# A change to a kernel

A Trainium2 kernel in Tile for eight cores. Each change is traced through the code before it is run; then its result is given, and at the end why.

## The inputs

From the reference program:

~~~python
D_MODEL = 2048
BATCH = 1
SEQ = 256
DEPTH = 2
HEAD_DIM = 128
MIX_WIDTH = D_MODEL
ATTN_HEADS = (MIX_WIDTH // 2) // HEAD_DIM
ATTN_WIDTH = ATTN_HEADS * HEAD_DIM
GMLP_WIDTH = MIX_WIDTH - ATTN_WIDTH
GMLP_GROUPS = 8
GMLP_GROUP_DIM = GMLP_WIDTH // GMLP_GROUPS
CHUNK = 128
DILATED_BRANCHES = ((128, 1), (512, 4), (2048, 16))
ROPE_THETA = 10000.0
D_FF = 4 * D_MODEL
NORM_EPS = 1e-6
LN_EPS = 1e-5
IN_WIDTH = 3 * ATTN_WIDTH + 2 * GMLP_WIDTH
kernel_name = "hybrid_dilated_attn_gmlp_trunk"
_drawn_inputs = setup_float32
def setup_float32(seed: int = 0) -> dict:
    key = jax.random.key(0)
    ks = jax.random.split(key, 13)
    f32 = jnp.float32
    nrm = lambda k, shape, s: jax.random.normal(k, shape, f32) * s
    return {
        "x": nrm(ks[0], (BATCH, SEQ, D_MODEL), 1.0),
        "norm1_g": 1.0 + nrm(ks[1], (DEPTH, D_MODEL), 0.02),
        "w_in": nrm(ks[2], (DEPTH, D_MODEL, IN_WIDTH), D_MODEL ** -0.5),
        "gmlp_ln_g": 1.0 + nrm(ks[3], (DEPTH, GMLP_GROUPS, GMLP_GROUP_DIM), 0.02),
        "gmlp_ln_b": nrm(ks[4], (DEPTH, GMLP_GROUPS, GMLP_GROUP_DIM), 0.02),
        "w_spatial": nrm(ks[5], (DEPTH, GMLP_GROUPS, CHUNK, CHUNK), CHUNK ** -0.5),
        "b_spatial": 1.0 + nrm(ks[6], (DEPTH, GMLP_GROUPS, CHUNK), 0.1),
        "w_out": nrm(ks[7], (DEPTH, MIX_WIDTH, D_MODEL), MIX_WIDTH ** -0.5),
        "norm2_g": 1.0 + nrm(ks[8], (DEPTH, D_MODEL), 0.02),
        "w_up": nrm(ks[9], (DEPTH, D_MODEL, D_FF), D_MODEL ** -0.5),
        "w_down": nrm(ks[10], (DEPTH, D_FF, D_MODEL), D_FF ** -0.5),
        "final_g": 1.0 + nrm(ks[11], (D_MODEL,), 0.02),
    }
def setup_float32(seed=0):
    import zlib
    import numpy as np
    out = dict(_drawn_inputs(seed))
    spreads = {}
    factors = {'norm1_g': 3.218, 'gmlp_ln_g': 7.991, 'gmlp_ln_b': 8.0, 'final_g': 8.41, 'norm2_g': 8.0}
    for name, (base, spread) in spreads.items():
        noise = np.random.default_rng([zlib.crc32(name.encode()), seed]).standard_normal(out[name].shape)
        drawn = base * np.exp(spread * noise) if base else spread * noise
        out[name] = __import__('jax').numpy.asarray(drawn.astype(out[name].dtype))
    for name, factor in factors.items():
        out[name] = (out[name] * factor).astype(out[name].dtype)
    return out
def setup_inputs():
    return {k: jnp.asarray(v).astype(jnp.bfloat16) for k, v in setup_float32(0).items()}
~~~

## The kernel

This version passes the check below.

~~~python
import numpy as np
import concourse.bass as bass
from contextlib import ExitStack
from concourse import mybir
A3 = ("core_a", "core_b", "hbm")
G = [list(range(8))]
AF = mybir.ActivationFunctionType
ALU = mybir.AluOpType
AX = mybir.AxisListType
ET = mybir.EngineType
BF = mybir.dt.bfloat16
F32 = mybir.dt.float32
D = 2048
T = 128
NBUF = 38
MM = 0.066
DEPTH = 3
AGL = 2.4
GC = 0.7978845608028654
def input_shard_spec():
    return {
        "norm2_g": (None, A3),
        "final_g": (A3,),
        "gmlp_ln_g": (None, A3, None),
        "gmlp_ln_b": (None, A3, None),
        "w_spatial": (None, A3, None, None),
        "b_spatial": (None, A3, None),
        "w_in": (None, None, A3),
        "w_out": (None, None, A3),
        "w_up": (None, None, A3),
    }
def _tables():
    import ml_dtypes
    bf = ml_dtypes.bfloat16
    i = np.arange(256)[:, None]
    j = np.arange(256)[None, :]
    dist = i - j
    ok = dist >= 0
    c = (ok & (dist <= 128)).astype(np.float64) + (ok & (dist % 4 == 0)) + (ok & (dist % 16 == 0))
    ln = np.where(c > 0, np.log(np.maximum(c, 1)), -1e30).astype(np.float32)
    hi = ln.astype(bf)
    lo = np.where(c > 0, ln - hi.astype(np.float32), 0).astype(bf)
    mask = np.concatenate([hi[:128, :128], lo[:128, :128], hi[128:], lo[128:]], axis=1)
    ident = np.eye(128, dtype=np.float32)
    rt = np.zeros((128, 128), np.float32)
    for m in range(64):
        rt[m + 64, m] = -1.0
    for m in range(64, 128):
        rt[m - 64, m] = 1.0
    triu = np.triu(np.ones((128, 128), np.float32))
    inv = 10000.0 ** (-np.arange(64) / 64.0)
    ang = np.arange(256)[None, :] * inv[:, None]
    sc = 128 ** -0.25
    cs = np.concatenate([np.concatenate([np.cos(ang)] * 2, 0), np.concatenate([np.sin(ang)] * 2, 0)], axis=1) * sc
    return ident.astype(bf), np.concatenate([rt, triu], axis=1).astype(bf), mask, cs.astype(np.float32)
def _depth(k):
    return 2 if k[0] in ("up", "dn") and k[1] == 1 else 3
class Op:
    __slots__ = ("eng", "dur", "rd", "wr", "tok", "fn", "prio", "net")
    def __init__(self, eng, dur, fn, rd=(), wr=(), tok=(), prio=1, net=None):
        self.eng, self.dur, self.fn = eng, dur, fn
        self.rd, self.wr, self.tok, self.prio, self.net = list(rd), list(wr), list(tok), prio, net
def _aps(xs):
    return [x.tensor.name for x in xs if hasattr(x, "tensor")]
WEIGHT = (0.0, 0.1, 0.2, 0.2, 0.3, 0.5, 1.5)
class Sched:
    def __init__(self, loads, emit_load, nslots):
        self.loads, self.emit_load = loads, emit_load
        self.nxt = 0
        self.free = {p: [0.0] * n for p, n in nslots.items()}
        self.uses = {k: u for k, p, u, c in loads}
        self.pool = {k: p for k, p, u, c in loads}
        self.T = {}
        self.clk = {e: 0.0 for e in ("PE", "DVE", "ACT", "POOL", "DMA", "SP")}
        self.fin = []
        self.pend = []
        self.threads = []
        self.now = 0.0
    def issue_time(self):
        k, p, u, c = self.loads[self.nxt]
        if not self.free[p]:
            return None
        t = max(self.clk["SP"], min(self.free[p]))
        d = _depth(k)
        if len(self.fin) >= d:
            t = max(t, self.fin[-d] + 0.1)
        return t
    def pump(self, now, force=False):
        while self.nxt < len(self.loads):
            t = self.issue_time()
            if t is None or (t > now and not force):
                return
            force = False
            k, p, u, c = self.loads[self.nxt]
            self.free[p].remove(min(self.free[p]))
            self.emit_load(k)
            self.clk["SP"] = t + 0.4
            self.pend.append((t + 1.2, k, c, self.nxt))
            self.fin.append(0.0)
            self.place()
            self.nxt += 1
    def place(self, upto=None):
        clk = self.clk["DMA"]
        rest = []
        for p in self.pend:
            enq, k, c, i = p
            st = max(clk, enq)
            clk = st + c
            self.fin[i] = clk + 0.2
            self.T[k] = clk + 0.4
            if upto is not None and enq <= upto:
                self.clk["DMA"] = clk
            else:
                rest.append(p)
        self.pend = rest
    def done(self, k):
        self.uses[k] -= 1
        if self.uses[k] == 0:
            self.free[self.pool[k]].append(self.clk["PE"] + 0.1)
    def spawn(self, g, h):
        try:
            self.threads.append([g, next(g), h])
        except StopIteration:
            pass
    def run(self):
        while self.threads:
            best = None
            for e in self.threads:
                o = e[1]
                t = self.clk[o.eng]
                ok = True
                for k in o.rd:
                    v = self.T.get(k)
                    if v is None:
                        if isinstance(k, tuple):
                            ok = False
                            break
                        continue
                    t = max(t, v)
                if not ok:
                    continue
                key = t + WEIGHT[o.prio] + 0.1 * e[2]
                if best is None or key < best[0]:
                    best = (key, e, t)
            if best is None:
                n0 = self.nxt
                self.pump(self.now, force=True)
                assert self.nxt > n0, "no runnable thread"
                continue
            if self.nxt < len(self.loads):
                it = self.issue_time()
                if it is not None and it <= best[2]:
                    self.pump(best[2])
                    continue
            _, e, st = best
            o = e[1]
            o.fn()
            self.now = max(self.now, st)
            end = st + o.dur
            self.clk[o.eng] = end
            for k in o.wr:
                self.T[k] = end + 0.17
            for k in o.tok:
                self.T[k] = end + 0.17
            if o.net is not None:
                key, c = o.net
                self.place(end + 0.45)
                d0 = max(self.clk["DMA"], end + 0.45)
                self.clk["DMA"] = d0 + c
                self.T[key] = d0 + c + 0.3
                self.place()
            try:
                e[1] = next(e[0])
            except StopIteration:
                self.threads.remove(e)
def kernel(tc, ins, outs):
    nc = tc.nc
    out = outs[0]
    c1, c2, cm, ccs = _tables()
    d_id = nc.inline_tensor(c1, name="k_ident")
    d_km = nc.inline_tensor(np.concatenate([c2, cm], axis=1), name="k_km")
    d_cs = nc.inline_tensor(ccs, name="k_cs")
    pid = nc.partition_id()
    with ExitStack() as st:
        cp = st.enter_context(tc.sbuf_pool(name="const", bufs=1))
        rp = st.enter_context(tc.sbuf_pool(name="recv", bufs=1))
        wip = st.enter_context(tc.sbuf_pool(name="wi", bufs=8))
        wp = st.enter_context(tc.sbuf_pool(name="wts", bufs=NBUF))
        sp = st.enter_context(tc.sbuf_pool(name="work", bufs=1))
        pp = st.enter_context(tc.psum_pool(name="ps", bufs=2))
        src = {}
        loads = []
        def add(key, ap, pool, uses, cost):
            src[key] = ap
            loads.append((key, pool, uses, cost))
        for c in range(2):
            add(("x", 0, c), ins["x"][0, 0:T, c * 1024:(c + 1) * 1024], "w", 1, 0.8)
            if c == 0:
                add(("k", "ident"), None, "c", 1, 0.2)
        for l in range(2):
            vin = ins["w_in"][l].rearrange("(R m p) n -> p R m n", R=8, m=2, p=128)
            for r in range(8):
                add(("in", l, r), vin[:, r, :, :], "wi", 2, 1.0)
            if l == 0:
                for c in range(2):
                    add(("x", 1, c), ins["x"][0, T:2 * T, c * 1024:(c + 1) * 1024], "w", 1, 0.8)
                for n_, c_ in (("cst", 0.8), ("km", 0.8), ("wsp", 0.35), ("bsp", 0.35), ("xt", 0.4)):
                    add(("k", n_), None, "c", 1, c_)
            else:
                add(("k", "fg"), None, "c", 1, 0.2)
            vo = ins["w_out"][l].rearrange("(kt p) n -> p kt n", p=128)
            for kq in range(4):
                add(("out", l, kq), vo[:, kq * 4:kq * 4 + 4, :], "w", 2, 0.86)
            vu = ins["w_up"][l].rearrange("(R m p) n -> p m R n", R=8, m=2, p=128)
            for m in range(2):
                for r in range(8):
                    add(("up", l, m, r), vu[:, m, r, :], "w", 2, 0.86)
            if l == 0:
                vd = ins["w_down"][0][bass.ds(pid * 1024, 1024), :].rearrange("(kt p) (hf n) -> p kt hf n", p=128, hf=2)
                for hf in range(2):
                    for kt in range(8):
                        add(("dn", 0, kt, "w", hf), vd[:, kt, hf, :], "w", 2, 0.86)
            else:
                vd = ins["w_down"][1].rearrange("(R kt p) (c n) -> p R kt c n", R=8, p=128, c=8)
                for kt in range(8):
                    for g in range(2):
                        add(("dn", 1, kt, g), vd[:, g * 4:g * 4 + 4, kt, bass.ds(pid, 1), :], "w", 2, 0.86)
        wt = {}
        consts = {}
        dmas = []
        def emit_load(key):
            if key[0] == "k":
                o_, i_ = consts[key[1]]
                wt[key] = o_
                throttled(key, o_, i_, key[1] not in ("cst", "km"))
                return
            nm = "w_" + "_".join(map(str, key))
            if key[0] == "in":
                t = wip.tile([128, 2, 640], BF, name=nm, tag="wi")
                v = t[:]
            else:
                t = wp.tile([128, 1024], BF, name=nm, tag="w")
                v = t[:].rearrange("p (a b) -> p a b", a=4) if key[0] == "out" or key[:2] == ("dn", 1) else t[:]
            if key[:2] == ("dn", 1):
                throttled(key, v.unsqueeze(2), src[key])
            else:
                throttled(key, v, src[key])
            wt[key] = v
        def throttled(key, o_, i_, small=False):
            ins_ = nc.sync.dma_start(out=o_, in_=i_).ins
            dp = _depth(key)
            if len(dmas) >= dp and not small:
                tc.add_manual_dep(ins_, dmas[-dp].name,
                                  mybir.DependencyInfo(mybir.DependencyClass.Sync, mybir.DependencyReason.DATA), reason="throttle")
            if not small:
                dmas.append(ins_)
        S = Sched(loads, emit_load, {"w": NBUF, "wi": 8, "c": 99})
        st.enter_context(tc.manual_schedule())
        xt = cp.tile([128, 2, 256], BF, name="xt")
        km = cp.tile([128, 1024], BF, name="km")
        cst = cp.tile([128, 2, 256], F32, name="cst")
        wsp = cp.tile([128, 2, 128], BF, name="wsp")
        bsp = cp.tile([128, 2, 128], BF, name="bsp")
        fg = cp.tile([128, 256], BF, name="fg")
        ident = cp.tile([128, 128], BF, name="ident")
        xo = ins["x"][0].rearrange("(h p) (c f) -> p h c f", p=128, c=8)
        consts.update({
            "ident": (ident[:], d_id[:, :]),
            "km": (km[:], d_km[:, :]),
            "xt": (xt[:].unsqueeze(2), xo[:, :, bass.ds(pid, 1), :]),
            "wsp": (wsp[:], ins["w_spatial"][:, 0, :, :].rearrange("l t s -> t l s")),
            "cst": (cst[:], d_cs[:, :].rearrange("p (a t) -> p a t", a=2)),
            "bsp": (bsp[:], ins["b_spatial"][:, 0, :].partition_broadcast(128)),
            "fg": (fg[:], ins["final_g"][:].partition_broadcast(128)),
        })
        mk = km[:, 256:1024]
        rows0 = cp.tile([16, 128], BF, name="rows0")
        nc.scalar.dma_start(out=rows0[:], in_=ins["norm1_g"][0].rearrange("(k p) -> k p", p=128))
        nc.scalar.preload_act_table(AF.Exp)
        S.clk["SP"] = 1.0
        S.pump(1.5)
        rows = cp.tile([10, 128], BF, name="rows")
        n1 = ins["norm1_g"][1].rearrange("(c m p) -> m c p", c=8, m=2)
        nc.gpsimd.dma_start(out=rows[0:2, :].unsqueeze(1), in_=n1[:, bass.ds(pid, 1), :])
        nc.gpsimd.dma_start(out=rows[2:6, :], in_=ins["norm2_g"][:, :].rearrange("l (m p) -> (l m) p", p=128))
        nc.gpsimd.dma_start(out=rows[6:8, :], in_=ins["gmlp_ln_g"][:, 0, :])
        nc.gpsimd.dma_start(out=rows[8:10, :], in_=ins["gmlp_ln_b"][:, 0, :])
        rT = km[:, 0:128]
        triu = km[:, 128:256]
        warm = cp.tile([128, 512], BF, name="warm")
        nc.vector.memset(warm[:], 0.0)
        onesb = cp.tile([128, 128], BF, name="onesb")
        nc.vector.memset(onesb[:], 1.0)
        dinv = cp.tile([8, 1], F32, name="dinv")
        nc.vector.memset(dinv[:], 1.0 / D)
        mhalf = cp.tile([128, 1], F32, name="mhalf")
        nc.vector.memset(mhalf[:], -0.5)
        snds = []
        for h in range(2):
            s_ = cp.tile([128, 8, T], BF, name=f"snd{h}")
            nc.vector.memset(s_[:], 0.0)
            snds.append(s_)
        sndd = [[snds[h], cp.tile([128, 8, T], BF, name=f"sndd{h}")] for h in range(2)]
        ac_slot = [nc.snap((pid * 5 + i) & 7, engines=[ET.Activation], min_val=0, max_val=7) for i in range(5)]
        rs_ = lambda t: ((pid + 8 * t) * 13) >> 6
        pe_r = {t: nc.snap(rs_(t), engines=[ET.PE], min_val=0, max_val=7) for t in (0, 1, 2, 4)}
        dv_slot = nc.snap((pid * 5 + 3) & 7, engines=[ET.DVE], min_val=0, max_val=7)
        dv_r = {t: nc.snap(rs_(t), engines=[ET.DVE], min_val=0, max_val=7) for t in (0, 1, 3)}
        B_ = {}
        for h in range(2):
            B_[("ys", h)] = rp.tile([128, 8, 2], F32, name=f"r_ys{h}")
            for m in range(2):
                B_[("xi", h, m)] = rp.tile([128, 8, T], BF, name=f"r_xi{h}{m}")
                B_[("x2", h, m)] = rp.tile([128, 8, T], BF, name=f"r_x2{h}{m}")
                B_[("dn", h, m)] = rp.tile([128, 8, T], BF, name=f"r_dn{h}{m}")
            for n in ("gm", "at", "z", "h7"):
                B_[(n, h)] = rp.tile([128, 8, T], BF, name=f"r_{n}{h}")
            B_[("s1", h)] = rp.tile([8, T], F32, name=f"r_s1{h}")
            B_[("s2", h)] = rp.tile([8, T], F32, name=f"r_s2{h}")
        R = {}
        for l in range(2):
            for h in range(2):
                for m in range(2):
                    R[("x2", l, h, m)] = B_[("x2", h, m)][:]
                    if l == 0:
                        R[("dn", l, h, m)] = B_[("dn", h, m)][:]
                for n in ("gm", "at", "z", "s2"):
                    R[(n, l, h)] = B_[(n, h)][:]
        for h in range(2):
            for m in range(2):
                R[("xi", 1, h, m)] = B_[("xi", h, m)][:]
                R[("y", h, m)] = B_[("x2", h, m)][:]
            for kt, b in enumerate((("z", h), ("at", h), ("gm", h), ("dn", h, 0), ("dn", h, 1), ("xi", h, 0), ("xi", h, 1), ("h7", h))):
                R[("hr", h, kt)] = B_[b][:]
            R[("s1", 1, h)] = B_[("s1", h)][:]
            R[("ys", h)] = B_[("ys", h)][:]
        keys = list(R)
        cc = st.enter_context(tc.collective(replica_groups=G, shared_outs=[t[:] for t in B_.values()], sems=len(keys)))
        sems = {k: cc.sems[i] for i, k in enumerate(keys)}
        def send(key, s, a2a=False, small=False):
            dst = R[key]
            if a2a:
                cc.remote_dma_broadcast_einops(dst, s, remote_sem=sems[key], rearrange="R p S f -> S p R f")
            elif small:
                cc.remote_dma_broadcast_einops(dst, s, remote_sem=sems[key], repeat="R p f -> S (R p) f")
            else:
                cc.remote_dma_broadcast_einops(dst, s, remote_sem=sems[key], repeat="R p f -> S p R f")
            cc.wait_inc(sems[key], 16, acquire=[dst])
        def Sd(key, s_, a2a=False, small=False):
            return Op("POOL", 0.1, lambda: send(key, s_, a2a, small and key[0] != "ys"), _aps([s_]), (), (), 0, (key, 0.03 if small else 0.75))
        def _cost(o_, ins_, ptr):
            n = o_.free_size()
            psum = any("PSUM" in str(i_.space) for i_ in ins_ if hasattr(i_, "tensor"))
            return n, psum
        def V(m, o_, *ar, c=None, rd=(), tok=(), prio=1, **kw):
            al = [x for x in list(ar) + list(kw.values()) if hasattr(x, "tensor")]
            n, psum = _cost(o_, al, 0)
            if c is None:
                c = 0.07 + n / 960 + (0.06 if any(x.free_size() == 1 for x in al[1:]) else 0)
            wr = [o_] + ([kw["accum_out"]] if "accum_out" in kw else [])
            return Op("DVE", c, lambda: getattr(nc.vector, m)(o_, *ar, **kw), _aps(al) + list(rd), _aps(wr), tok, prio)
        def A(o_, i_, f_, rd=(), tok=(), prio=1, **kw):
            al = [i_] + [x for x in kw.values() if hasattr(x, "tensor")]
            c = (0.055 if "PSUM" in str(i_.space) else 0.095) + i_.free_size() * 0.00084
            c += (0.09 if "accum_out" in kw else 0) + (0.09 if any(hasattr(x, "tensor") and k != "accum_out" for k, x in kw.items()) else 0)
            wr = [o_] + ([kw["accum_out"]] if "accum_out" in kw else [])
            return Op("ACT", c, lambda: nc.scalar.activation(o_, i_, f_, **kw), _aps(al) + list(rd), _aps(wr), tok, prio)
        def A2(c, *a_, **k_):
            o = A(*a_, **k_)
            o.dur = c
            return o
        def Pw(o_, prio=0):
            return Op("POOL", 0.66, lambda: nc.gpsimd.tensor_tensor(o_, o_, mhalf[:], ALU.pow), _aps([o_]), _aps([o_]), (), prio)
        def Pe(dur, fn, rd=(), wr=(), tok=(), prio=1):
            r_ = [x if isinstance(x, tuple) else x.tensor.name for x in rd]
            return Op("PE", dur, fn, r_, _aps(wr), tok, prio)
        def mm_ps(h, name):
            return pp.tile([128, 512], F32, name=name, tag=f"mm{h}")
        def sm_ps(h, name, dt=F32, g="A"):
            return pp.tile([128, 512 if dt == F32 else 1024], dt, name=name, tag=f"sm{g}{h}", bufs=1)
        def wk(h, name, shape, dt=F32, bufs=1):
            return sp.tile(shape, dt, name=f"{name}{h}", tag=f"{name}{h}", bufs=bufs)
        identf = cp.tile([128, 128], F32, name="identf")
        nc.vector.tensor_copy(identf[:], ident[:])
        vec0 = cp.tile([128, 16], F32, name="vec0")
        vec = cp.tile([128, 10], F32, name="vec")
        WT, E = {}, {}
        g1 = lambda m: vec[:, m:m + 1]
        g2 = lambda l, m: vec[:, 2 + 2 * l + m:3 + 2 * l + m]
        gam = lambda l: vec[:, 6 + l:7 + l]
        bet = lambda l: vec[:, 8 + l:9 + l]
        pw_ = sm_ps(1, "pwarm")
        for _ in range(4):
            nc.tensor.matmul(pw_[:], lhsT=warm[:, 0:128], rhs=warm[:], start=True, stop=True)
        pv = sm_ps(0, "pv", BF)
        nc.tensor.transpose(pv[:, 0:16], rows0[:, :], ident[0:16, 0:16])
        nc.vector.tensor_copy(vec0[:], pv[:, 0:16])
        KV = {}
        def t_rnorm(h, l, key, tok, csr_box=None):
            p = sm_ps(h, "rn")
            rc = wk(h, "rc", [128, 1], bufs=2)
            yield Pe(0.1, lambda: nc.tensor.matmul(p[:, 0:1], lhsT=R[key], rhs=dinv[:], start=True, stop=True), [key], [p[:]], prio=0)
            yield V("tensor_scalar", rc[:], p[:, 0:1], 1e-6, None, ALU.add, prio=0)
            yield Pw(rc[:])
            yield from t_bcast(h, l, rc, tok, csr_box)
        BOX = {}
        def t_bcast(h, l, rc, tok, want_csr):
            p2 = sm_ps(h, "rbp")
            rb = wk(h, "rb", [128, T], bufs=2)
            yield Pe(0.28, lambda: nc.tensor.matmul(p2[:, 0:T], lhsT=rc[:].to_broadcast([128, 128]), rhs=identf[:], start=True, stop=True),
                     [rc[:]], [p2[:]], prio=1)
            if not want_csr:
                BOX[tok] = (rb, rc, None)
                yield A(rb[:], p2[:, 0:T], AF.Copy, tok=[tok], prio=0)
                return
            yield A(rb[:], p2[:, 0:T], AF.Copy, prio=0)
            csr = wk(h, "csr", [128, 2, T])
            BOX[tok] = (rb, rc, csr)
            yield V("tensor_tensor", csr[:], cst[:, :, h * T:(h + 1) * T], p2[:, 0:T].unsqueeze(1).to_broadcast([128, 2, T]), ALU.mult,
                    rd=[("k", "cst")], tok=[tok], prio=0)
        def t_sumsq(h, key, xr):
            sq = wk(h, "sq", [128, 2, T], BF)
            yield A(sq[:], xr[:], AF.Square)
            ps = sm_ps(h, "ss")
            def f():
                for m in range(2):
                    nc.tensor.matmul(ps[0:1, 0:T], lhsT=onesb[:, 0:1], rhs=sq[:, m, :], start=(m == 0), stop=(m == 1))
            yield Pe(0.13, f, [sq[:]], [ps[:]], prio=1)
            row = wk(h, "ssrow", [1, T])
            yield A(row[:], ps[0:1, 0:T], AF.Copy)
            yield Sd(key, row[:], small=True)
        def t_norm0(h, ss2, rc):
            nq = 2 + 2 * h
            for q in range(nq):
                w_ = 2048 // nq
                c, o = (q * w_) // 1024, (q * w_) % 1024
                jk = wk(h, "rlu", [128, 1024], BF)
                yield A(jk[:, 0:w_], wt[("x", h, c)][:, o:o + w_], AF.Square, accum_out=ss2[:, q:q + 1], prio=5 if h else 3)
                if o + w_ == 1024:
                    S.done(("x", h, c))
            yield V("tensor_reduce", rc[:], ss2[:, 0:nq], AX.X, ALU.add, c=0.1)
            yield V("tensor_scalar", rc[:], rc[:], 1.0 / D, 1e-6, ALU.mult, ALU.add)
            yield Pw(rc[:])
            yield from t_bcast(h, 0, rc, ("csr", 0, h), True)
        def t_vec():
            pv2 = sm_ps(1, "pv2", BF, "G")
            yield Pe(0.07, lambda: nc.tensor.transpose(pv2[:, 0:10], rows[:, :], ident[0:10, 0:10]), [("rows",)], [pv2[:]], prio=0)
            yield V("tensor_copy", vec[:], pv2[:, 0:10], prio=0, tok=[("vec",)])
        def t_xres(l, prio):
            px = sm_ps(1, "px2", BF, "G")
            def f():
                for m in range(2):
                    nc.tensor.transpose(px[:, m * T:(m + 1) * T], xt[:, l, m * 128:(m + 1) * 128], ident[:])
            yield Pe(0.14, f, [("k", "xt"), ("x0", 1, 3)], [px[:]], prio=prio)
            xr = wk(l, "xres", [128, 2, T], bufs=2)
            XR[l] = xr
            yield A(xr[:], px[:, 0:2 * T].rearrange("p (m t) -> p m t", m=2), AF.Copy, tok=[("xr0", l)], prio=prio)
        def t_wt(l, prio, g):
            pw = sm_ps(1, "pw", BF, "G")
            yield Pe(0.07, lambda: nc.tensor.transpose(pw[:, 0:128], wsp[:, l, :], ident[:]), [("k", "wsp"), ("x0", 1, 3), ("xr0", 1)][:2 + l], [pw[:]], prio=prio)
            w = cp.tile([128, 128], BF, name=f"WT{l}")
            yield V("tensor_tensor", w[:], pw[:, 0:128], triu, ALU.mult, rd=[("k", "km")], prio=prio)
            pr = sm_ps(1, "pr", F32, "G")
            yield Pe(0.07, lambda: nc.tensor.matmul(pr[:, 0:128], lhsT=onesb[:], rhs=w[:], start=True, stop=True), [w[:]], [pr[:]], prio=prio)
            e = cp.tile([128, 128], F32, name=f"E{l}")
            WT[l] = w
            E[l] = e
            yield V("scalar_tensor_tensor", e[:], pr[:, 0:128], bet(l), bsp[:, l, :], ALU.mult, ALU.add,
                    rd=[("k", "bsp"), ("vec",)], tok=[("WT", l)], prio=prio)
        def t_setup():
            yield from t_xres(0, 1)
            yield from t_wt(0, 1, 0)
            yield from t_xres(1, 2)
        XR = {}
        def t_gu(h, l, z, gl):
            rb = BOX[("csr", l, h)][0]
            xx = wk(h, "xu", [128, 128])
            yield V("tensor_tensor", xx[:].unsqueeze(1), z[:, bass.ds(dv_r[3], 1), :], rb[:].unsqueeze(1), ALU.mult, rd=[("z", l, h)], prio=1)
            x2_ = wk(h, "xu2", [128, 128])
            yield A(x2_[:], xx[:], AF.Square, prio=1)
            yield V("scalar_tensor_tensor", x2_[:], x2_[:], 1.0 / 0.044715, xx[:], ALU.add, ALU.mult, prio=1)
            yield A(x2_[:], x2_[:], AF.Tanh, scale=0.044715 * GC, prio=1)
            yield V("scalar_tensor_tensor", gl[:], x2_[:], 1.0, xx[:], ALU.add, ALU.mult, tok=[("gu", l, h)], prio=1)
        def t_gmlp(h, l, z, ptv):
            rb, rc, _ = BOX[("csr", l, h)]
            gu = wk(h, "gu", [128, 128])
            S.spawn(t_gu(h, l, z, gu), h)
            xx = wk(h, "xx", [128, 128])
            yield A(xx[:], ptv[:, 0:128], AF.Copy, scale=rc[:])
            x2_ = wk(h, "x2_", [128, 128])
            yield A(x2_[:], ptv[:, 0:128], AF.Square, scale=rc[:])
            v = wk(h, "v", [128, 128], BF, bufs=2)
            VV[(l, h)] = v
            yield A(v[:], ptv[:, 128:256], AF.Copy, scale=rc[:], tok=[("v", l, h)])
            yield V("scalar_tensor_tensor", x2_[:], x2_[:], 1.0 / 0.044715, xx[:], ALU.add, ALU.mult)
            yield A(x2_[:], x2_[:], AF.Tanh, scale=0.044715 * GC)
            gl = wk(h, "gl", [128, 128])
            yield V("scalar_tensor_tensor", gl[:], x2_[:], 1.0, xx[:], ALU.add, ALU.mult)
            bs = wk(h, "bs", [128, 6])
            yield V("bn_stats", bs[:], gl[:], c=0.2)
            mv = wk(h, "mv", [128, 2])
            yield V("bn_aggr", mv[:], bs[:], c=0.18)
            rs = wk(h, "rs", [128, 1])
            yield V("tensor_scalar", rs[:], mv[:, 1:2], 4e-5, None, ALU.add, c=0.17)
            yield Pw(rs[:])
            xh = wk(h, "xh", [128, 128], BF)
            yield V("tensor_scalar", xh[:], gl[:], mv[:, 0:1], rs[:], ALU.subtract, ALU.mult, c=0.26)
            pg = sm_ps(h, "pg", F32, "G")
            yield Pe(0.07, lambda: nc.tensor.matmul(pg[:, 0:T], lhsT=xh[:], rhs=WT[l][:], start=True, stop=True),
                     [xh[:], ("WT", l)], [pg[:]], prio=0)
            gm0 = wk(h, "gm0", [128, T])
            yield V("scalar_tensor_tensor", gm0[:], pg[:, 0:T], gam(l), E[l][:], ALU.mult, ALU.add)
            gm = wk(h, "gm", [128, T], BF)
            yield V("scalar_tensor_tensor", gm[:], gm0[:], 0.5, gu[:], ALU.mult, ALU.mult, c=0.21, rd=[("gu", l, h)])
            yield Sd(("gm", l, h), gm[:])
        QK, VV = {}, {}
        def t_base(h, g, tok, rd):
            base = wk(h, "base", [128, 2, T])
            BOX[tok] = base
            yield Op("ACT", 0.0, lambda: None, rd, (), (), 3)
            xr = XR[h]
            for m in range(2):
                yield A(base[:, m, :], xr[:, m, :], AF.Copy, scale=g(m), rd=rd + [("vec",)], tok=[tok] if m else [], prio=3)
        def t_zev(h, l, pz, bl, last):
            for i in bl:
                b, o = (0, i) if i < 3 else (1, i - 3)
                if i == 3:
                    yield V("tensor_copy", snds[h][:, bass.ds(dv_slot, 1), :], pz[b][:, o * T:(o + 1) * T].unsqueeze(1), c=0.31, prio=2 if h and l == 0 else 0)
                    continue
                yield A2(0.31, snds[h][:, bass.ds(ac_slot[i], 1), :], pz[b][:, o * T:(o + 1) * T].unsqueeze(1), AF.Copy, prio=2 if h and l == 0 else 0)
            if last:
                yield Sd(("z", l, h), snds[h][:], a2a=True)
        def t_dnev(h, l, m, hf, p):
            sn = sndd[h][m]
            o = sn[:, hf * 4:hf * 4 + 4, :].rearrange("p j t -> p (j t)")
            yield A(o[:, 0:256], p[:, 0:256], AF.Copy)
            yield V("tensor_copy", o[:, 256:512], p[:, 256:512], tok=[("dnev", l, h, m, hf)])
            if hf == 1:
                yield Sd(("dn", l, h, m), sn[:], a2a=True)
        def t_hsend(h, hd, k):
            for kt in (k, k + 1):
                o = Sd(("hr", h, kt), hd[:, kt, :])
                if h == 0:
                    o.prio = 6
                    if kt >= 2:
                        o.rd.append(("hr", h, kt - 2))
                yield o
        def t_upev(h, b, pu, hd, tok):
            rb2 = BOX[("rb2",) + tok[1:3]][0]
            rl_ = wk(h, "rlu", [128, 4, T])
            yield V("scalar_tensor_tensor", rl_[:], pu[:].rearrange("p (j t) -> p j t", j=4), 0.0,
                    rb2[:].unsqueeze(1).to_broadcast([128, 4, T]), ALU.max, ALU.mult)
            if tok[1] == 0:
                yield A(hd[:, b * 4:(b + 1) * 4, :], rl_[:], AF.Square, tok=[tok])
                return
            for q in range(2):
                k = b * 4 + q * 2
                yield A(hd[:, k:k + 2, :], rl_[:, q * 2:q * 2 + 2, :], AF.Square)
                S.spawn(t_hsend(h, hd, k), h)
        def t_out_ev(h, l, p, xr, base):
            for m in range(2):
                xg = wk(h, "xg", [128, T], BF, bufs=2)
                yield V("scalar_tensor_tensor", xg[:], p[:, m * T:(m + 1) * T], g2(l, m), base[:, m, :], ALU.mult, ALU.add, prio=0)
                yield Sd(("x2", l, h, m), xg[:])
            xn = wk(h, "xres", [128, 2, T], bufs=2)
            XR[h] = xn
            yield V("tensor_tensor", xn[:], xr[:], p[:, 0:2 * T].rearrange("p (m t) -> p m t", m=2), ALU.add, tok=[("xn", l, h)])
            yield from t_sumsq(h, ("s2", l, h), xn)
            yield from t_rnorm(h, l, ("s2", l, h), ("rb2", l, h))
        def t_sum0(h, xr, base):
            xn = wk(h, "xres", [128, 2, T], bufs=2)
            XR[h] = xn
            px = sm_ps(h, "psum0", F32, "G")
            for m in range(2):
                def f():
                    for r in range(8):
                        nc.tensor.matmul(px[:, m * T:(m + 1) * T], lhsT=ident[:], rhs=R[("dn", 0, h, m)][:, r, :],
                                         start=(r == 0), stop=(r == 7))
                yield Pe(0.55, f, [("dn", 0, h, m)], [px[:]], prio=0)
                xg = wk(h, "xg", [128, T], BF, bufs=2)
                yield V("scalar_tensor_tensor", xg[:], px[:, m * T:(m + 1) * T], g1(m), base[:, m, :], ALU.mult, ALU.add, prio=0)
                yield Sd(("xi", 1, h, m), xg[:])
            yield V("tensor_tensor", xn[:], xr[:], px[:, 0:2 * T].rearrange("p (m t) -> p m t", m=2), ALU.add, tok=[("xr1", h)], prio=2)
            yield from t_sumsq(h, ("s1", 1, h), xn)
            yield from t_rnorm(h, 1, ("s1", 1, h), ("csr", 1, h), True)
        def t_tail(h, p):
            s2 = wk(h, "s2_", [128, 2])
            for m in range(2):
                y = wk(h, "ys", [128, 128], BF, bufs=2)
                yield V("tensor_tensor", y[:], p[:, m * 128:(m + 1) * 128], fg[:, m * 128:(m + 1) * 128], ALU.mult, prio=0)
                junk = wk(h, "junk", [128, 128], BF)
                yield A(junk[:], p[:, m * 128:(m + 1) * 128], AF.Square, accum_out=s2[:, m:m + 1], prio=0)
                yield Sd(("y", h, m), y[:])
            yield Sd(("ys", h), s2[:], small=True)
            st_ = wk(h, "st_", [128, 1])
            yield V("tensor_reduce", st_[:], R[("ys", h)], AX.XY, ALU.add, rd=[("ys", h)], c=0.1, prio=0)
            ri = wk(h, "ri", [128, 1])
            yield V("tensor_scalar", ri[:], st_[:], 1.0 / D, 1e-6, ALU.mult, ALU.add, c=0.1, prio=0)
            yield Pw(ri[:])
            ov = out[0, h * T:(h + 1) * T, :].rearrange("p (r m f) -> p r m f", r=8, m=2)
            o = wk(h, "big", [128, 8, 2, 128], BF)
            for q in range(2):
                rr = slice(q * 4, q * 4 + 4)
                for m in range(2):
                    yield V("tensor_scalar", o[:, rr, m, :], R[("y", h, m)][:, rr, :], ri[:], None, ALU.mult, rd=[("y", h, m)], c=0.26, prio=0)
                eng = (nc.sync, nc.scalar)[q]
                yield Op(("SP", "ACT")[q], 0.1, lambda: eng.dma_start(out=ov[:, rr], in_=o[:, rr]), _aps([o[:]]), (), (), 0)
        def t_main(h):
            if h == 1:
                yield from t_vec()
            x0 = wk(h, "big", [128, 16, T], BF)
            ss2 = wk(h, "ss2", [128, 4])
            for c in range(2):
                w = None
                px = sm_ps(h, "px", BF, "AG"[c])
                def f():
                    for j in range(8):
                        nc.tensor.transpose(px[:, j * T:(j + 1) * T], wt[("x", h, c)][:, j * 128:(j + 1) * 128], ident[:])
                yield Pe(0.55, f, [("x", h, c), ("vec0",)], [px[:]], prio=1)
                pv_ = px[:].rearrange("p (j t) -> p j t", j=8)
                k0 = c * 8
                yield V("tensor_tensor", x0[:, k0:k0 + 4, :], pv_[:, 0:4, :],
                        vec0[:, k0:k0 + 4].unsqueeze(2).to_broadcast([128, 4, T]), ALU.mult, tok=[("x0", h, 2 * c)], prio=0)
                if h == 1 and c == 0:
                    yield V("tensor_tensor", x0[:, k0 + 4:k0 + 8, :], pv_[:, 4:8, :],
                            vec0[:, k0 + 4:k0 + 8].unsqueeze(2).to_broadcast([128, 4, T]), ALU.mult, tok=[("x0", h, 2 * c + 1)], prio=0)
                    continue
                for j in range(4, 8):
                    yield A(x0[:, k0 + j, :], pv_[:, j, :], AF.Copy, scale=vec0[:, k0 + j:k0 + j + 1],
                            tok=[("x0", h, 2 * c + 1)] if j == 7 else [], prio=0)
            rc = wk(h, "rc", [128, 1], bufs=2)
            S.spawn(t_norm0(h, ss2, rc), h)
            if h == 1:
                S.spawn(t_setup(), h)
            for l in range(2):
                pz = [mm_ps(h, "pz0"), mm_ps(h, "pz1")]
                def zmm(r, m, bl, act, first, last):
                    for i in bl:
                        b, o = (0, i) if i < 3 else (1, i - 3)
                        nc.tensor.matmul(pz[b][:, o * T:(o + 1) * T], lhsT=wt[("in", l, r)][:, m, i * 128:(i + 1) * 128],
                                         rhs=act, start=first and o == 0, stop=last and i in (2, 4))
                if l == 0:
                    for r in range(6):
                        for m in range(2):
                            yield Pe(5 * MM, lambda: zmm(r, m, range(5), x0[:, 2 * r + m, :], r == 0 and m == 0, False),
                                     [("in", 0, r), ("x0", h, r // 2)], [q[:] for q in pz], prio=3)
                    for bl in ((0, 1, 2), (3, 4)):
                        for r in (6, 7):
                            def f():
                                for m in range(2):
                                    zmm(r, m, bl, x0[:, 2 * r + m, :], False, r == 7 and m == 1)
                            yield Pe(2 * len(bl) * MM, f, [("in", 0, r), ("x0", h, 3)], [pz[bl[0] // 3][:]], prio=3)
                        S.spawn(t_zev(h, l, pz, bl, bl[0] == 3), h)
                else:
                    for m in range(2):
                        for bl in ((0, 1, 2), (3, 4)):
                            for r in range(8):
                                yield Pe(len(bl) * MM, lambda: zmm(r, m, bl, R[("xi", l, h, m)][:, r, :], m == 0 and r == 0, m == 1 and r == 7),
                                         [("in", l, r), ("xi", l, h, m)], [pz[bl[0] // 3][:]], prio=3)
                            if m == 1:
                                S.spawn(t_zev(h, l, pz, bl, bl[0] == 3), h)
                for r in range(8):
                    S.done(("in", l, r))
                z = R[("z", l, h)]
                setup = [("xr0", 1)] if l == 0 and h == 1 else []
                prt = sm_ps(h, "prt")
                ptv = sm_ps(h, "ptv", BF, "G")
                def f():
                    for a in range(2):
                        nc.tensor.matmul(prt[:, a * T:(a + 1) * T], lhsT=rT, rhs=z[:, bass.ds(pe_r[a], 1), :], start=True, stop=True)
                    nc.tensor.transpose(ptv[:, 0:128], z[:, bass.ds(pe_r[4], 1), :].rearrange("p o t -> p (o t)"), ident[:])
                    nc.tensor.transpose(ptv[:, 128:256], z[:, bass.ds(pe_r[2], 1), :].rearrange("p o t -> p (o t)"), ident[:])
                yield Pe(0.28, f, [("z", l, h), ("csr", l, h)] + setup, [prt[:], ptv[:]], prio=0)
                rb, rc, csr = BOX[("csr", l, h)]
                S.spawn(t_gmlp(h, l, z, ptv), h)
                S.spawn(t_base(h, lambda m: g2(l, m), ("base2", l, h), [("xr0" if l == 0 else "xr1", h)]), h)
                t1 = wk(h, "t1", [128, 2, T])
                for a in range(2):
                    yield V("tensor_tensor", t1[:, a:a + 1, :], z[:, bass.ds(dv_r[a], 1), :], csr[:, 0:1, :], ALU.mult, rd=[("z", l, h)], prio=0)
                t2 = wk(h, "t2", [128, 2, T])
                yield V("tensor_tensor", t2[:], prt[:, 0:2 * T].rearrange("p (a t) -> p a t", a=2),
                        csr[:, 1, :].unsqueeze(1).to_broadcast([128, 2, T]), ALU.mult, prio=0)
                qk = wk(h, "qk", [128, 2, T], BF, bufs=2)
                QK[(l, h)] = qk
                yield V("tensor_tensor", qk[:], t1[:], t2[:], ALU.add, tok=[("qk", l, h)], c=0.46, prio=0)
                nk = T * (h + 1)
                ps = sm_ps(h, "psc")
                mo = 0 if h == 0 else 256
                def f():
                    nc.tensor.matmul(ps[:, 0:nk], lhsT=ident[:], rhs=mk[:, mo:mo + nk], start=True, stop=False)
                    nc.tensor.matmul(ps[:, 0:nk], lhsT=ident[:], rhs=mk[:, mo + nk:mo + 2 * nk], start=False, stop=False)
                    for b in range(h + 1):
                        nc.tensor.matmul(ps[:, b * T:(b + 1) * T], lhsT=qk[:, 0, :], rhs=QK[(l, b)][:, 1, :], start=False, stop=(b == h))
                yield Pe(0.2 * (h + 1), f, [("qk", l, b) for b in range(h + 1)] + [("k", "km")], [ps[:]], prio=0)
                nb = wk(h, "nb", [128, 1])
                yield V("tensor_reduce", nb[:], ps[:, 0:nk], AX.X, ALU.max, negate=True, c=0.07 + nk / 960, prio=0)
                P = wk(h, "P", [128, 256], BF)
                ls = wk(h, "ls", [128, 1])
                yield A(P[:, 0:nk], ps[:, 0:nk], AF.Exp, bias=nb[:], accum_out=ls[:], prio=0)
                rl = wk(h, "rl", [128, 1])
                yield V("reciprocal", rl[:], ls[:], c=0.2, prio=0)
                Pn = wk(h, "Pn", [128, 256], BF)
                yield V("tensor_scalar", Pn[:, 0:nk], P[:, 0:nk], rl[:], None, ALU.mult, c=0.2, prio=0)
                pt = sm_ps(h, "pt", BF)
                def f():
                    for b in range(h + 1):
                        nc.tensor.transpose(pt[:, b * T:(b + 1) * T], Pn[:, b * T:(b + 1) * T], ident[:])
                yield Pe(0.07 * (h + 1), f, [Pn[:]], [pt[:]], prio=0)
                PT = wk(h, "PT", [128, 256], BF)
                yield V("tensor_copy", PT[:, 0:nk], pt[:, 0:nk], prio=0)
                po = sm_ps(h, "po")
                def f():
                    for b in range(h + 1):
                        nc.tensor.matmul(po[:, 0:T], lhsT=VV[(l, b)][:], rhs=PT[:, b * T:(b + 1) * T], start=(b == 0), stop=(b == h))
                yield Pe(0.07 * (h + 1), f, [PT[:]] + [("v", l, b) for b in range(h + 1)], [po[:]], prio=0)
                at = wk(h, "at", [128, T], BF)
                yield A(at[:], po[:, 0:T], AF.Copy, prio=0)
                yield Sd(("at", l, h), at[:])
                p = mm_ps(h, "po_")
                for s_, kqs in (("at", (0, 1)), ("gm", (2, 3))):
                    for m in range(2):
                        def f():
                            for r in range(8):
                                nc.tensor.matmul(p[:, m * T:(m + 1) * T], lhsT=wt[("out", l, kqs[r // 4])][:, r % 4, m * 128:(m + 1) * 128],
                                                 rhs=R[(s_, l, h)][:, r, :], start=(s_ == "at" and m == 0 and r == 0),
                                                 stop=(s_ == "gm" and m == 1 and r == 7))
                        yield Pe(8 * MM, f, [(s_, l, h)] + [("out", l, k) for k in kqs], [p[:]], prio=2)
                    for k in kqs:
                        S.done(("out", l, k))
                yield Op("PE", 0.0, lambda: None, [("base2", l, h)], (), (), 0)
                S.spawn(t_out_ev(h, l, p, XR[h], BOX[("base2", l, h)]), h)
                if l == 0 and h == 1:
                    yield from t_wt(1, 1, 0)
                hd = wk(h, "hid", [128, 8, T], BF)
                pu = [mm_ps(h, "pup0"), mm_ps(h, "pup1")]
                plan = [(0, r, (b,)) for r in range(8) for b in range(2)] + [(1, r, (0,)) for r in range(8)] + [(1, r, (1,)) for r in range(8)]
                for m, r, bl in plan:
                    def f():
                        for b in bl:
                            for j in range(4):
                                mt = b * 4 + j
                                nc.tensor.matmul(pu[b][:, j * T:(j + 1) * T], lhsT=wt[("up", l, m, r)][:, mt * 128:(mt + 1) * 128],
                                                 rhs=R[("x2", l, h, m)][:, r, :], start=(m == 0 and r == 0 and j == 0),
                                                 stop=(m == 1 and r == 7 and j == 3))
                    yield Pe(4 * len(bl) * MM, f, [("x2", l, h, m), ("up", l, m, r)], [pu[b][:] for b in bl], prio=4 + (h == 0 and l == 1))
                    if bl == (1,):
                        S.done(("up", l, m, r))
                    if m == 1 and r == 7:
                        if bl == (0,):
                            yield Op("PE", 0.0, lambda: None, [("rb2", l, h)], (), (), 0)
                        S.spawn(t_upev(h, bl[0], pu[bl[0]], hd, ("hid", l, h, bl[0])), h)
                xr = XR[h]
                if l == 1:
                    p = mm_ps(h, "pdn")
                    def f():
                        for m in range(2):
                            nc.tensor.matmul(p[:, m * T:(m + 1) * T], lhsT=xr[:, m, :], rhs=identf[:], start=(m == 0), stop=False)
                    yield Pe(0.5, f, [("xn", l, h)], [p[:]], prio=3)
                    for kt in range(8):
                        for g in range(2):
                            def f():
                                for j in range(4):
                                    nc.tensor.matmul(p[:, 0:256], lhsT=R[("hr", h, kt)][:, g * 4 + j, :], rhs=wt[("dn", 1, kt, g)][:, j, :],
                                                     start=False, stop=(kt == 7 and g == 1 and j == 3))
                            yield Pe(8 * MM, f, [("hr", h, kt), ("dn", 1, kt, g)], [p[:]], prio=4 + (h == 0))
                            S.done(("dn", 1, kt, g))
                    S.spawn(t_tail(h, p), h)
                    return
                S.spawn(t_base(h, g1, ("base1", h), [("xn", l, h)]), h)
                for hf in range(2):
                    p = [mm_ps(h, "pdn0"), mm_ps(h, "pdn1")]
                    order = [(kt, m) for kt in range(4) for m in range(2)]
                    order += [(kt, m) for m in range(2) for kt in range(4, 8)] if hf else [(kt, m) for kt in range(4, 8) for m in range(2)]
                    for kt, m in order:
                        def f():
                            w = wt[("dn", l, kt, "w", hf)]
                            for j in range(4):
                                nc.tensor.matmul(p[m][:, j * T:(j + 1) * T], lhsT=w[:, j * 256 + m * 128:j * 256 + m * 128 + 128],
                                                 rhs=hd[:, kt, :], start=(kt == 0 and j == 0), stop=(kt == 7 and j == 3))
                        yield Pe(4 * MM, f, [("hid", l, h, kt // 4), ("dn", l, kt, "w", hf)], [p[m][:]], prio=4)
                        if m == 1:
                            S.done(("dn", l, kt, "w", hf))
                        if kt == 7:
                            S.spawn(t_dnev(h, l, m, hf, p[m]), h)
                yield Op("PE", 0.0, lambda: None, [("base1", h)], (), (), 0)
                S.spawn(t_sum0(h, xr, BOX[("base1", h)]), h)
        for h in range(2):
            S.spawn(t_main(h), h)
        S.T[("vec0",)] = 5.0
        S.T[("rows",)] = 9.0
        S.clk["PE"] = 5.0
        S.clk["SP"] = 1.0
        S.run()
~~~

## The check

Each version is built for the chip and then run in the instruction-level simulator with its race detector on. The run must end, and the outputs must be finite and agree with the reference within bounds. A version can fail by a data race, a semaphore race, a deadlock, NaN or inf, wrong values, a read of memory that it has not written, or a refusal by the build. The simulator fills memory that was never written with NaN and refuses most reads of bytes that still belong to an earlier tile. Tile gives a tile its slot at its first write; tiles of one tag take their slots in the order in which the code first writes them, while other ready work may be reordered; a deadlock over slots is found when the kernel is built.

## Change 1, to the kernel above

~~~diff
--- before.py
+++ after.py
@@ -54,7 +54,7 @@
     cs = np.concatenate([np.concatenate([np.cos(ang)] * 2, 0), np.concatenate([np.sin(ang)] * 2, 0)], axis=1) * sc
     return ident.astype(bf), np.concatenate([rt, triu], axis=1).astype(bf), mask, cs.astype(np.float32)
 def _depth(k):
-    return 2 if k[0] in ("up", "dn") and k[1] == 1 else 3
+    return 2 if k[0] in ("out", "up", "dn") and k[1] == 1 else 3
 class Op:
     __slots__ = ("eng", "dur", "rd", "wr", "tok", "fn", "prio", "net")
     def __init__(self, eng, dur, fn, rd=(), wr=(), tok=(), prio=1, net=None):
@@ -533,7 +533,7 @@
         def t_dnev(h, l, m, hf, p):
             sn = sndd[h][m]
             o = sn[:, hf * 4:hf * 4 + 4, :].rearrange("p j t -> p (j t)")
-            yield A(o[:, 0:256], p[:, 0:256], AF.Copy)
+            yield A(o[:, 0:256], p[:, 0:256], AF.Copy, tok=[("dnea", l, h, m, hf)])
             yield V("tensor_copy", o[:, 256:512], p[:, 256:512], tok=[("dnev", l, h, m, hf)])
             if hf == 1:
                 yield Sd(("dn", l, h, m), sn[:], a2a=True)
@@ -768,6 +768,8 @@
                     return
                 S.spawn(t_base(h, g1, ("base1", h), [("xn", l, h)]), h)
                 for hf in range(2):
+                    if hf:
+                        yield Op("PE", 0.0, lambda: None, [(n, l, h, m, 0) for n in ("dnea", "dnev") for m in range(2)], (), (), 4)
                     p = [mm_ps(h, "pdn0"), mm_ps(h, "pdn1")]
                     order = [(kt, m) for kt in range(4) for m in range(2)]
                     order += [(kt, m) for m in range(2) for kt in range(4, 8)] if hf else [(kt, m) for kt in range(4, 8) for m in range(2)]
~~~

### Trace

1. Hunks in order.
 - `_depth` returns 2 for `("out", 1, kq)` as well. It feeds `issue_time` (model time) and `throttled` (which earlier DMA gets the manual dep). It affects four loads into pool tag "w".
 - In `t_dnev`, the ACT copy of `p[:, 0:256]` gains `tok=[("dnea", l, h, m, hf)]`. Its operands are unchanged.
 - In `t_main`, ahead of the `hf == 1` pair `pdn0`/`pdn1` (tag `mm{h}`, two slots), a zero-length PE `Op` reads four tokens. It emits no instruction.

2. Does the wider `_depth` test hit unintended keys? Keys are `("x",h,c)`, `("k",name)`, `("in",l,r)`, `("out",l,kq)`, `("up",l,m,r)` and `("dn",...)`. Only `("out",1,0..3)` changes from 3 to 2. `("out",0,kq)` has `k[1]==0` and stays at 3.

3. Could the shorter throttle index badly or form a cycle? The line is `if len(dmas) >= dp and not small: tc.add_manual_dep(ins_, dmas[-dp].name, ...)`. At `("out",1,0)` the list ends with `("in",1,6)` and `("in",1,7)`, because `fg` is small and is not appended. The new target is `in,1,6`; before it was `in,1,5`. For `out,1,1` it is `in,1,7`, and for `out,1,3` it is `out,1,1`. Each target was emitted earlier on the same `nc.sync` queue, so every edge points backward. The DMA page's point that one queue does not order completions makes the dropped edge worth testing. These edges are called "throttle", though, and each load fills its own tile `t`, whose readers depend on that load. No consumer relies on a neighbour's edge. In `issue_time`, `self.fin[-d]` with d=2 is legal when `len(self.fin) >= d`. No fault comes from this hunk.

4. Is `tok` accepted by `A`? The signature is `def A(o_, i_, f_, rd=(), tok=(), prio=1, **kw)`. `tok` is a named parameter, so it does not reach `nc.scalar.activation`. `run` sets `self.T[k] = end + 0.17` for it.

5. Are all four tokens produced before the new Op needs them, or does `run` reach `assert self.nxt > n0`? For `hf=0`, `order` is (0,0),(0,1),…,(3,1), then `[(kt, m) for kt in range(4, 8) for m in range(2)]`, ending (7,0),(7,1). `if kt == 7: S.spawn(t_dnev(h, l, m, hf, p[m]), h)` fires for m=0 and m=1, after the respective yields resume. When the loop advances to `hf=1`, both threads exist. They give `("dnea",0,h,0,0)`, `("dnev",0,h,0,0)` and the same for m=1. The comprehension builds `(n, l, h, m, 0)` with n over "dnea","dnev" and m over 0,1, so the tuples match in order and length. With l=0 the path is reached; l=1 returns earlier.

6. Can those producers be blocked in turn? The ops in `t_dnev` read `_aps([p])`, a plain name; a missing plain name only does `continue`. At `hf=0` there is no `Sd`. They are always runnable, so no cycle of generators forms. The comprehension's `m` and `n` have their own scope, and `order` rebinds `m` anyway.

7. What does the wait alter in the slots? `p = [mm_ps(h, "pdn0"), mm_ps(h, "pdn1")]` for `hf=1` takes both `mm{h}` slots at its first `start=True` matmuls. Now both halves of each old bank, `p[:, 0:256]` on ACT and `p[:, 256:512]` on DVE, are emitted before those writes. All old readers therefore precede the new writers in program order, and Tile can place the release waits. An order in which a matmul is written ahead of its slot's last reader is excluded here.

8. Could the delay reorder another shared tag? The other half uses PSUM tags ending in its own `h`. Within one half, the next `mm{h}` user is `pz` at l=1, whose first matmul needs `("xi",1,h,m)`, sent by `t_sum0` after `("dn",0,h,m)`, sent after the `hf=1` evictions. For `sm`, `csr` at l=1 gates `prt`, and `rb2` gates `t_upev`, so `ss`, `rn` and `rbp` stay between the same neighbours.

9. Sends: `sndd[h][m]` still gets columns 0–3 at `hf=0` and 4–7 at `hf=1`, then `if hf == 1: yield Sd(...)`. The emitted order does not depend on a core's number, as `pid` enters only through register offsets, so all cores issue sends alike. `done` for the dn weights merely comes later in model time.

10. No tensor operand, shape or arithmetic changes. The riskiest access is the `hf=1` matmul into the reused `mm{h}` banks, closed by the new Op on `dnea`/`dnev`. What remains is that the greedy emission order shifts elsewhere in a way not computed here. Forecast: a pass.

Verdict before the run: it passes the check (chance of passing: 92 in 100).

### Result

The version passed the check.

## Why change 1 passed

A near version deadlocked:

~~~text
concourse.bass_interp.DeadlockException: Deadlock detected!
Tile pdn0_1636 (needed by I-1642, InstMatmult from kernel.py::778) is waiting for a slot of tag 'mm1' of pool 'ps' (bufs=2); all of that tag's slots are held by pdn0_1428, pdn1_1429.
[cut]
~~~

From that version to this one:

~~~diff
--- before.py
+++ after.py
@@ -534,5 +534,5 @@
             sn = sndd[h][m]
             o = sn[:, hf * 4:hf * 4 + 4, :].rearrange("p j t -> p (j t)")
-            yield A(o[:, 0:256], p[:, 0:256], AF.Copy)
+            yield A(o[:, 0:256], p[:, 0:256], AF.Copy, tok=[("dnea", l, h, m, hf)])
             yield V("tensor_copy", o[:, 256:512], p[:, 256:512], tok=[("dnev", l, h, m, hf)])
             if hf == 1:
@@ -769,4 +769,6 @@
                 S.spawn(t_base(h, g1, ("base1", h), [("xn", l, h)]), h)
                 for hf in range(2):
+                    if hf:
+                        yield Op("PE", 0.0, lambda: None, [(n, l, h, m, 0) for n in ("dnea", "dnev") for m in range(2)], (), (), 4)
                     p = [mm_ps(h, "pdn0"), mm_ps(h, "pdn1")]
                     order = [(kt, m) for kt in range(4) for m in range(2)]
~~~

The weak place is the second down-projection pass of the first layer. `p = [mm_ps(h, "pdn0"), mm_ps(h, "pdn1")]` is taken for `hf` 0 and again for `hf` 1 from tag `mm{h}`, which has two slots, so the second pair needs both first tiles released. The first pair's readers sit in spawned `t_dnev` threads. Unfenced, only the greedy key orders them: an eviction can start 0.17 after its matmul and carries `WEIGHT` 0.1, a total of 0.27; the next matmul carries 0.3. If its other data are ready, an ACT or DVE clock running more than 0.03 beyond that start lets the matmul be written first.

The near version has the `_depth` edit but no fence. Its message names `pdn0_1636` waiting for `mm1`, with both slots held by `pdn0_1428, pdn1_1429`. That edit alone parts it from the passing kernel before the change: the shorter throttle depth shifted model times and a matmul was written ahead of an eviction; which copy came late is not printed. In the kernel before the change the emitted order alone protected these lines.

Now the zero-length PE `Op` requires `dnea` and `dnev` for both `m`. `run` treats a missing tuple token as not ready, so all four copies are written first. The rule comes from the code and the message.

On a chip. No chip run of this version is shown, and a pass in the simulator leaves that open.

The trace in hindsight. Step 7 decided it, with steps 5 and 6 showing that the tokens must appear; the cause is the real one. One claim in step 8 is false for one tile: `("xi",1,h,m)` is "sent by `t_sum0` after `("dn",0,h,m)`, sent after the `hf=1` evictions". For `m` 0 that covers only the `m` 0 evictions. The first matmul of `pz[1]` also runs at `m` 0, needs of the sends only `("xi", 1, h, 0)`, and may want the slot whose eviction belongs to `m` 1; no token orders these, only the emitted order. The pass settles that the emitted order caused no deadlock here, and settles step 10's doubt about shifts elsewhere. Other timings are not run. In step 3, the throttle targets it names recount correctly, but "No fault comes from this hunk" is false: without the fence, this hunk alone turned the passing kernel into the version that deadlocked, through the model times in `issue_time`.

To carry over. When an edit changes modelled load times in a kernel whose emission order comes from a greedy clock, check for each reused PSUM tag that a token or the order of yields within one generator, rather than a small gap in the keys, puts every reader of the old tile ahead of the first matmul into the new one.
